# A change to a kernel

A Trainium2 kernel in raw Bass. Each change is traced through the code before it is run; then its result is given, and at the end why.

## The inputs

From the reference program:

~~~python
D_MODEL = 1024
BATCH = 1
SEQ = 1024
DEPTH = 1
N_MEM = 256
A_HEADS = 4
A_HEAD_DIM = 64
A_V_DIM = 2 * A_HEAD_DIM
B_GROUPS = ((128, 1), (512, 4), (2048, 16))
B_HEADS_PER_GROUP = 4
B_HEAD_DIM = 128
C_HEADS = 4
C_HEAD_DIM = 128
N_BRANCHES = 3
BRANCH_WIDTH = 512
D_FF = -(-8 * D_MODEL // (3 * 256)) * 256
Q_BLOCK = 128
EPS = 1e-6
ALIBI_MAX_BIAS = 8.0
A_QK_COLS = A_HEADS * 2 * A_HEAD_DIM
A_V_COLS = A_HEADS * A_V_DIM
B_COLS = len(B_GROUPS) * B_HEADS_PER_GROUP * B_HEAD_DIM
C_Q_COLS = C_HEADS * C_HEAD_DIM
IN_SIZES = (A_QK_COLS, A_QK_COLS, A_V_COLS, B_COLS, B_COLS, B_COLS, C_Q_COLS)
D_IN = sum(IN_SIZES)
DEPTH_2 = 2
MEM_LEN = 256
HEAD_DIM = 64
N_MIX_HEADS = D_MODEL // HEAD_DIM
N_MEM_HEADS = 4
N_TOK_HEADS = N_MIX_HEADS - N_MEM_HEADS
TOK_WIDTH = N_TOK_HEADS * HEAD_DIM
MEM_WIDTH = N_MEM_HEADS * HEAD_DIM
MIX_WIDTH = TOK_WIDTH + MEM_WIDTH
Q_LORA = 384
KV_LORA = 256
QK_NOPE = 64
QK_ROPE = 32
V_DIM = HEAD_DIM
QK_DIM = QK_NOPE + QK_ROPE
CONV_W = 4
def setup_inputs(seed=0):
    out = dict(first_inputs(seed))
    for name, value in second_inputs(seed + 1).items():
        if name != "x":
            out[name + "_2"] = value
    return out
def setup_inputs(seed=0):
    import zlib
    import numpy as np
    out = dict(_drawn_inputs(seed))
    spreads = {}
    factors = {'norm_mix': 3.367,
     'b_gate': 8.0,
     'a_q_norm': 5.952,
     'a_k_norm': 6.366,
     'a_lambda_k1': 8.0,
     'a_lambda_q2': 8.0,
     'a_subln': 6.578,
     'b_q_norm': 8.0,
     'b_k_norm': 8.0,
     'mem_norm': 8.0,
     'c_q_norm': 8.0,
     'c_k_norm': 8.0,
     'norm_ffn': 3.95,
     'mem_2': 3.108,
     'mla_q_norm_2': 8.0,
     'mla_w_uq_2': 2.713,
     'mla_kv_norm_2': 8.0,
     'lru_conv_b_2': 6.271,
     'lru_b_rgate_2': 64.0,
     'lru_b_igate_2': 64.0,
     'w_mem_kv_2': 2.995,
     'ln_g_2': 3.972,
     'ln_b_2': 3.506}
    for name, (base, spread) in spreads.items():
        noise = np.random.default_rng([zlib.crc32(name.encode()), seed]).standard_normal(out[name].shape)
        drawn = base * np.exp(spread * noise) if base else spread * noise
        out[name] = __import__('jax').numpy.asarray(drawn.astype(out[name].dtype))
    for name, factor in factors.items():
        out[name] = (out[name] * factor).astype(out[name].dtype)
    return out
~~~

## The kernel

This version passes the check below. Parts that the changes do not touch are left out, as marked.

~~~python
import math
from contextlib import ExitStack
import numpy as np
import concourse.bass as bass
from concourse import mybir
from concourse.alu_op_type import AluOpType as ALU
F = mybir.dt.float32
R = mybir.dt.float32r
I32 = mybir.dt.int32
ACT = mybir.ActivationFunctionType
AX = mybir.AxisListType
T = 1024
EPS = 1e-6
LAMBDA_INIT = 0.8 - 0.6 * math.exp(-0.3 * 0)
ALPHA = 4.0 ** 0.25
NEG = -1e30
A_TAB = 385
B_TAB = (772, 384, 384)
GATE_ORDER = (0, 2, 1)
# ... lines 20 to 25 stand in the diff
def weight_plan():
    plan, extra = [], {}
    def add(*parts):
        plan.append(list(parts))
    for c in range(4):
# ... lines 31 to 42 left out
            add(("w_in", 0, 8, [(1536 + o, 128), (3072 + o, 128)]))
        add(("w_in", 0, 8, [(4608 + (4 + j) * 128, 128), (4608 + (8 + j) * 128, 128)]))
        if j % 2 == 0:
            add(("w_in", 0, 8, [(4608 + j * 128, 256)]))
    for g in GATE_ORDER:
# ... lines 48 to 55 stand in the diff
        for f in range(f0, f0 + nf):
            add(("w_ffn_gate", 0, 8, [(f * 128, 128)]), ("w_ffn_up", 0, 8, [(f * 128, 128)]))
        for c in range(2):
            add(("w_ffn_down", f0 * 128, nf, [(512 * c, 512)]))
        f0 += nf
# ... lines 61 to 72 left out
    for c in range(4):
        if c >= 2:
            extra[len(plan)] = c - 2
        add(("w_out_2", c % 2 * 512, 4, [(c // 2 * 512, 512)]))
# ... lines 77 to 80 left out
    for c in range(4):
        if c >= 2:
            extra[len(plan)] = c - 2
        add(("w_out_2", 1024 + c % 2 * 512, 4, [(c // 2 * 512, 512)]))
    return plan, extra
# ... lines 86 to 103 left out
        self.full, self.read, self.before = (filled, use), (drained, use), (drained, use - 1)
# ... lines 105 to 113 left out
class Slots:
    def __init__(self, bufs):
        self.bufs, self.free, self.i = bufs, [[] for _ in bufs], 0
    def take(self):
        i = self.i
        self.i = (i + 1) % len(self.bufs)
        return i, self.bufs[i], flat(self.free[i])
def flat(*signals):
    out = []
    for s in signals:
        if isinstance(s, list):
            out += flat(*s)
        elif s is not None:
            out.append(s)
    return out
# ... lines 129 to 145 left out
def build(nc, d):
    plan, extra = weight_plan()
    sizes = [sum(part_size(p) for p in parts) for parts in plan]
# ... lines 149 to 152 left out
    with ctx:
        sems, counted = {}, {}
        def semaphore(name):
# ... lines 156 to 165 left out
        KB = 1024
# ... lines 167 to 171 left out
        assert 512 + 4 * NCOL + 4 * 448 <= 7 * KB, NCOL
# ... lines 173 to 178 left out
        whi = [at(f"whi{i}", [2048], R, SPL + 16 * KB * i) for i in range(2)]
        wlo = [at(f"wlo{i}", [2048], R, SPL + 16 * KB * i + 8 * KB) for i in range(2)]
        hhi = at("hhi", [8, T], R, H)
        hlo = at("hlo", [8, T], R, H + 32 * KB)
        def rest(name, shape, dtype, off):
            n = 4 * int(np.prod(shape))
            assert REST + off + n <= END, (name, REST + off + n - END)
            return at(name, shape, dtype, REST + off)
        every = [(ctx.enter_context(nc.psum_tensor(f"ps{i}", [128, 512], F)), semaphore(f"filled{i}"),
                  semaphore(f"drained{i}"), [0]) for i in range(8)]
# ... lines 189 to 199 left out
        def load(name, dst, src, *after):
            r = Rec()
            r.dst, r.src, r.after, r.landed = dst, src, flat(*after), signal("ld_" + name, 16)
            emit("load", r)
            return r.landed
        def store(name, dst, src, *after):
            r = Rec()
            r.dst, r.src, r.after, r.landed = dst, src, flat(*after), signal("st_" + name, 16)
            emit("store", r)
            return r.landed
        ws = {"loaded": 0, "split": 0, "used": 0}
        raw_free, spl_free, spl_done = [[], []], [[], []], {}
        ring, n = {}, 0
        for i in range(len(plan)):
# ... lines 214 to 220 stand in the diff
            if i >= len(plan):
                return
            ws["loaded"] += 1
            r = Rec()
            r.buf, r.n, r.raw_free = i % 2, sizes[i], flat(raw_free[i % 2])
            r.src = d["W"][starts[i]:starts[i + 1]].rearrange("(p n) -> p n", p=128)
            r.landed = signal(f"raw{i % 2}", 16)
            emit("w_load", r)
        def bufs_of(i):
# ... lines 230 to 242 stand in the diff
                cut = slice(o, min(o + step, n))
                r.raw, r.hi, r.lo, r.free = raw[b][:, cut], h[:, cut], l[:, cut], free
                r.loaded = (semaphore(f"raw{b}"), 16 * (i // 2 + 1))
                r.by_pool = by_pool
                if by_pool:
                    r.lo_done = signal("w_pool")
                else:
                    r.hi_done, r.lo_done = signal("w_hi"), signal("w_lo")
                spl_done[i] = r.lo_done
                emit("w_split", r)
                if o + step >= n:
                    raw_free[b] = [r.lo_done]
                    w_load()
            for o in range(0, n, step):
                w_todo.append((i, lambda o=o: part(o)))
            if w_eager[0]:
                w_pump(i)
        def w_pump(chunk=-1):
            if w_todo and chunk < 0:
# ... lines 262 to 272 stand in the diff
            def __init__(self):
                self.i = ws["used"]
                ws["used"] += 1
                if self.i == 0:
                    w_split()
                w_pump(self.i)
                self.split = spl_done[self.i]
                self.bufs = bufs_of(self.i)
            def part(self, j):
                o = sum(part_size(p) for p in plan[self.i][:j])
                p = plan[self.i][j]
                n = part_size(p)
                return tuple(w[:, o:o + n].rearrange("p (k c) -> p k c", k=p[2]) for w in self.bufs)
            def done(self, full):
                if self.i in ring:
                    spl_free[ring[self.i]] = [full]
                    w_split()
# ... lines 290 to 299 left out
        def split_half(src, scale, k, hf, *free):
            r = Rec()
            cut = sl(512 * hf, 512)
            r.src, r.hi, r.lo, r.scale = src[:, k, cut], hhi[:, k, cut], hlo[:, k, cut], scale
            r.free = flat(*free)
# ... lines 305 to 307 left out
        def mm3(place, out, lhs, rhs, nk, split, *operands, last=True, blocks=None, start=True, stop=True):
# ... lines 309 to 311 left out
            r.split, r.operands = split, flat(*operands)
# ... lines 313 to 316 left out
        def stat(n):
            if st_n[0] + n > 384:
                st_n[0] = 0
            o = st_n[0]
            st_n[0] += n
            return stats[:, o:o + n]
# ... lines 323 to 329 left out
        t_ident = load("ident", ident[:, :], d["ident"])
        t_hn = signal("half_set")
        emit("half_neg")
        def rstd(r, ss, n, summed):
            r.ss, r.ss_n, r.summed, r.rstd = ss, n, summed, signal("rstd")
        def row_sq(r):
            r.summed = signal("row_squared")
            rstd(r, r.ss, r.n, r.summed)
# ... lines 338 to 341 left out
        def row_T(src, t, ready, dst=None, unmix=False):
# ... lines 343 to 347 left out
            nk = src.shape[-1] // 128
            for q0 in range(0, nk, 4):
                nb = min(4, nk - q0)
                r = Rec()
                r.src, r.nb, r.ready, r.place = src[:, q0 * 128:(q0 + nb) * 128], nb, flat(ready), TB.take()
                r.hi, r.lo = hi_t[:, q0:q0 + nb, cut], lo_t[:, q0:q0 + nb, cut]
# ... lines 354 to 360 left out
        mhi = rest("mhi", [8, 256], R, 48 * KB)
        mlo = rest("mlo", [8, 256], R, 56 * KB)
        min_ = [rest(f"min{i}", [T], F, (64 + 4 * i) * KB) for i in range(2)]
        gbm = rest("gbm", [T], F, 72 * KB)
        t_m = [load(f"mem{t}", min_[t][:, :], d["mem"][t * 128:(t + 1) * 128, :]) for t in range(2)]
        t_gbm = load("gbm", gbm[:, :], d["mem_norm_b"])
        w_load()
        t_cols = load("cols", cols[:, :], d["cols"])
        t_x = {t: load(f"x{t}", xin[t][:, :], mixed_rows(d["x"], t)) for t in range(2)}
        t_gb1 = load("gb1", gb1[:, :], d["norm_mix_b"])
        w_load()
        t_x.update({t: load(f"x{t}", xin[t][:, :], mixed_rows(d["x"], t)) for t in range(2, 8)})
        mT = []
        def m_row(t):
            r = Rec()
            r.src, r.junk, r.ss, r.n, r.loaded = min_[t][:, :], sq[:, :], stat(1), T, [t_m[t]]
# ... lines 377 to 385 left out
        w_split()
# ... lines 387 to 391 left out
        def x_row(t):
            r = Rec()
            r.src, r.junk, r.ss, r.n, r.loaded = xin[t][:, :], sq[:, :], stat(1), T, [t_x[t]]
# ... lines 395 to 406 left out
        junk = rest("junk", [64], F, 88 * KB + 512)
# ... lines 408 to 410 left out
        def tok_groups(ch, part, ntok, nk, pair, width, evac, *ready, row_ready=None):
            w = ch.part(part)
            for t in range(ntok):
                p = DB.take()
                mm3(p, p.ps[:, 0:width], views(pair, sl(t * 128, 128)), views(w, slice(0, width)), nk,
                    ch.split, *ready, row_ready(t) if row_ready else None)
# ... lines 417 to 436 left out
        def qk_out(q):
            q.frees = [flat(free) for _, _, free in q.outs]
            emit("qk_out", q)
            q.done(q.turned.read)
        def qk_evac(t, place, dh, outs, done):
# ... lines 442 to 448 left out
            q.sq, q.nb, q.nb_free, q.sq_free = qk_sq[q.z], qk_n[q.z], flat(qk_n_free[q.z]), flat(qk_sq_free[q.z])
            q.scaled = None
            ss = stat(q.nseg)
# ... lines 452 to 455 left out
            rstd(q, ss, dh, signal("qk_summed"))
# ... lines 457 to 470 left out
        def evac(place, dsts, *free):
            r = Rec()
            r.place, r.dsts, r.free = place, dsts, flat(*free)
            emit("evac", r)
            return place.read
        class Att:
# ... lines 477 to 479 left out
            def scores(self, u):
# ... lines 481 to 484 left out
                u.qk_ready = flat(u.ready())
                for comp in u.comps:
                    np_ = len(comp.pieces)
                    mx = stat(np_)
                    o0 = o = comp.col
                    for p, (q, rhs, bias) in enumerate(comp.pieces):
# ... lines 491 to 500 left out
                    x.den = stat(1)
                    x.nm = mx if np_ == 1 else stat(1)
# ... lines 503 to 510 left out
            def combine(self, u):
                if len(u.comps) == 1:
                    return
                r = stat(2)
# ... lines 515 to 535 left out
            def values(self, u):
                u.v_place = self.ob.take()
                u.v_ready = flat(u.vready, u.v_at() if u.v_at else None)
# ... lines 539 to 637 left out
        t_tabA = {0: load("tabA0", atab[0][:, 0:4 * A_TAB], d["tabA"][0], mT[0].full, mT[1].full)}
# ... lines 639 to 685 left out
        bPT = [rest(f"bPT{i}", [1152], F, o) for i, o in enumerate((53 * KB + 512, 58 * KB, 73 * KB))]
# ... lines 687 to 713 left out
        def projV0(j):
# ... lines 715 to 724 left out
            for s in range(2):
                by_tok = bV0[s][:, :, :].rearrange("p x (s r) -> p r (x s)", r=4)
                for hf in range(2):
                    p = DB.take()
                    m = mm3(p, p.ps[:, :], views(w, sl(s * 128, 128)), views(hpair, sl(hf * 512, 512)), 8, ch.split)
# ... lines 730 to 753 left out
        t_tabA[1] = load("tabA1", atab[1][:, 0:4 * A_TAB], d["tabA"][1], c_free)
# ... lines 755 to 761 left out
        def next_table(h):
            if 1 <= h < 3:
                t_tabA[h + 1] = load(f"tabA{h + 1}", atab[(h + 1) % 2][:, 0:4 * A_TAB], d["tabA"][h + 1], a_units[8 * h - 1].exps)
# ... lines 765 to 767 left out
        for h in range(4):
            for qt in range(8):
                q, k, tb = aq[h % 2], ak[h % 2], atab[h % 2]
                res, at_ = key_order(qt)
                cut = slice(qt * 128, (qt + 1) * 128)
                comps = []
                for c in range(2):
                    half = slice(64 * c, 64 * c + 64)
                    pieces = []
                    for p in (0, 2):
                        step = at_[p + 1] - at_[p]
                        bias = tb[:, at_[p]:at_[p] + 2 * step].rearrange("p (g c) -> p g c", g=2)[:, :, 0:256]
                        pieces.append(([q[half, cut]] * 2, [k[half, 256 * x:256 * x + 256] for x in res[p:p + 2]], bias))
                    comps.append(comp(T * c, pieces))
                u = unit(comps, lambda h=h: [a_fin[h], t_tabA[h]], 64 ** -0.5, 8, 128,
                         [aV[:, 2 * x + y, (h % 2) * 128:(h % 2) * 128 + 128] for x in res for y in range(2)], post_norm, fin_T,
# ... lines 784 to 812 left out
        ohi = rest("ohi", [4, T], R, 48 * KB)
        olo = rest("olo", [4, T], R, 64 * KB)
        scr = Slots([rest(f"scr{i}", [512], F, (80 + 2 * i) * KB + 512) for i in range(4)])
        mix_done, mix_rows, gm = {}, {}, {"branch": None}
        def mix_split(hf, *ks):
            for k in ks:
                mix_rows[k, hf] = split_half(mix, 0.5, k, hf, mix_done[k, hf], gm["gate"])
        def gates():
            for g in GATE_ORDER:
                first = g == GATE_ORDER[0]
                def split_out():
                    for c in range(4):
                        r = Rec()
                        r.src, r.hi, r.lo = orw[:, c, :], ohi[:, c, :], olo[:, c, :]
                        r.free = flat(gm["load"], b_read, gm["branch"])
                        r.hi_done, r.lo_done = signal("out_hi"), signal("out_lo")
                        emit("out_split", r)
                    osp[:] = [r.lo_done]
                    if g != GATE_ORDER[-1]:
                        nxt = GATE_ORDER[GATE_ORDER.index(g) + 1]
                        gm["load"] = load(f"out{nxt}", orw[:, :, :], d["outs"][nxt], (t_outA, t_outB, t_outC)[nxt], osp)
# ... lines 834 to 836 left out
                for dd in range(8):
                    if first and dd == 1:
# ... lines 839 to 841 left out
                    for hf in range(2):
# ... lines 843 to 845 left out
                        mm3(r.gate, r.gate.ps[:, :], views(ch.part(0), slice(0, 128)), views(hpair, r.cut), 8, ch.split)
                        r.si, r.t, r.t_free = scr.take()
                        r.bias = hb_gate[:, g * 8 + dd:g * 8 + dd + 1]
# ... lines 849 to 852 left out
                    waiting.append((dd, ch, halves))
                    if first and dd == 0:
                        continue
                    end = g == GATE_ORDER[-1] and dd == 7
                    for dd_, ch, halves in waiting:
                        for hf, r in enumerate(halves):
# ... lines 859 to 861 left out
                            gm["branch"] = mm3(r.branch, r.branch.ps[:, :], views(ch.part(1), slice(0, 128)),
                                               views((ohi, olo), r.cut), 4, ch.split, osp)
                            r.mix, r.first, r.mix_free = mix[:, dd_, r.cut], first, flat(b_free) if first else []
                            r.mixed = r.branch.read if first else signal("mix_added")
                            emit("gate_mix", r)
                            scr.free[r.si] = [r.mixed]
# ... lines 868 to 873 stand in the diff
        attB = Att([x[:, :] for x in bE], [x[:, :] for x in bPT], [x[:, :] for x in bO], SB2, OB)
        for s_ in (attB.E, attB.PT, attB.O):
            s_.free = [list(a_done) for _ in s_.bufs]
        b_free = a_done
        btab_free = a_done
        boT_free = a_done
        for j in range(4):
            t_tab = load(f"tabB{j}", btab[:, :], d["tabB"][j], btab_free)
# ... lines 882 to 908 left out
            def fills():
# ... lines 910 to 915 left out
                else:
                    for i in range(4):
                        scr.free[i] = [b_fin[3], qk_n_free]
                    gm["load"] = load("out0", orw[:, :, :], d["outs"][0], t_outA, units[7].s_full)
# ... lines 920 to 929 left out
        b_read = [u.fin, u.v_full, u.exps[-1], u.s_full]
        b_free = [b_read, t_outB]
        TB = TB_TWO
        DB = DB_ALL
# ... lines 934 to 943 stand in the diff
                if j not in got:
                    got[j] = [Chunk(), Chunk()]
                return got[j]
            return [lambda: pair(0), lambda: pair(1)]
        def row_tiles(chunks, lhs, blocks, add, finish, by_block=False):
            w_eager[0] = True
            def some(t, p, cs_, todo, n):
                nk = 8 // len(cs_)
                for x, ch in enumerate(cs_):
                    got = [b for b in todo if b[1] // nk == x]
                    if got:
                        rhs = tuple((lambda k, w=w: w[:, k % nk, :]) for w in ch.part(0))
                        m = mm3(p, p.ps[:, :], lhs(t), rhs, 0, ch.split,
# ... lines 957 to 959 left out
            def numbered(t):
                return [(i, k, made) for i, (k, made) in enumerate(blocks(t))]
            for t0 in (0, 4):
                for j in range(2):
                    chs = chunks[j]
                    if by_block and not t0 and not j:
                        places = [DB.take() for t in range(4)]
                        n = len(blocks(0))
                        for i in range(n):
                            for t, p in enumerate(places):
                                some(t, p, chs(), numbered(t)[i:i + 1], n)
                        for t, p in enumerate(places):
# ... lines 972 to 985 left out
        def add_rows(name):
            def add(t, j, p):
                r = Rec()
                r.place, r.o, r.before = p, x1[:, t, j * 512:(j + 1) * 512], flat(x1_done[t])
                emit("row_add", r)
                x1_done[t] = p.read
            return add
        mix_split(0, 5, 6, 7)
# ... lines 994 to 1005 stand in the diff
            row_scale(r)
            yield
            p = row_T(xsf[t % 2][:, :], t, r.scaled)
            h_at[t], xsf_free[t % 2] = p.read, p.full
# ... lines 1010 to 1018 stand in the diff
            cut = slice(hf * 512, hf * 512 + 512)
            r.gate = DB.take()
            mm3(r.gate, r.gate.ps[:, :], views(ch.part(0), slice(0, 128)), views(hpair, cut), 8, ch.split, h_at[4 * hf + 3])
            tick()
            r.up = DB.take()
            m = mm3(r.up, r.up.ps[:, :], views(ch.part(1), slice(0, 128)), views(hpair, cut), 8, ch.split)
# ... lines 1025 to 1028 left out
            r.hi, r.lo = fh[:, cut], fl[:, cut]
# ... lines 1030 to 1034 left out
        for nf in FFN_PARTS:
            got = []
            if f0 == 0:
                chs, taken, made = [Chunk(), Chunk()], [strips.take(), strips.take()], [[], []]
                for hf in range(2):
                    for f in range(2):
                        m2 = f_half(chs[f], taken[f][1], taken[f][2], hf, made[f])
# ... lines 1042 to 1048 stand in the diff
                    ch = Chunk()
                    fi, pair, f_free = strips.take()
                    made = []
                    for hf in range(2):
                        m2 = f_half(ch, pair, f_free, hf, made)
# ... lines 1054 to 1060 left out
            def strips_of(t, got=got):
                return [(k, g[3][t // 4]) for k, g in enumerate(got)]
            f0 += nf
            if f0 < 22:
                add = add_rows("ffn")
                for c in range(2):
                    ch = Chunk()
                    for t in range(8):
                        p = DB.take()
                        m = mm3(p, p.ps[:, :], rows_of(t), views(ch.part(0), slice(0, 512)), nf, ch.split, blocks=strips_of(t))
                        add(t, c, p)
                    ch.done(m)
# ... lines 1073 to 1079 stand in the diff
            def x2_row(t):
                x2_st[t] = store("x2", mixed_rows(d["x2"], t), x1[:, t, :], x1_done[t])
# ... lines 1082 to 1089 stand in the diff
            m = row_tiles([lambda: pairs_[0], lambda: pairs_[1]], rows_of, strips_of, add_rows("ffn"), x2_row)
        ffn_done = m
        w_eager[0] = True
        kv = [rest(f"kv{l}", [2, 2, 256], F, (72 + 4 * l) * KB) for l in range(2)]
        kv_tok = [None, None]
        def x2_free():
            return flat(x2_st[7], list(x2_last.values()))
        for l in range(2):
            ch = Chunk()
            for s in range(2):
                p = DB.take()
                m = mm3(p, p.ps[:, 0:256], views(ch.part(0), slice(s * 128, s * 128 + 128)), views((m2h, m2l), slice(0, 256)), 8,
                        ch.split, m2_lo)
# ... lines 1103 to 1108 left out
            drain(tok_groups(ch, 0, 2, 8, (m2h, m2l), 256, ev))
# ... lines 1110 to 1113 left out
        chi = rest("chi", [5, T], R, 32 * KB)
        clo = rest("clo", [5, T], R, 52 * KB)
# ... lines 1116 to 1123 left out
        scr_free = flat(scr.free)
        t_pos = load("pos", pos[:, :], d["pos"], scr_free)
        ang_done, t_rope = signal("angles"), signal("rope")
        rope_free = flat(ffn_done, scr_free)
        emit("rope")
        zt, z_last = {}, []
        def z_row(t):
            rr = []
            for o, n, name in ((0, 384, "q_norm"), (384, 256, "kv_norm")):
                r = Rec()
                r.src, r.junk, r.ss, r.n, r.loaded = z[:, t, o:o + n], jk[:, 0:n], stat(1), n, [zt[t]]
                row_sq(r)
                r.out, r.gain, r.free = r.src, col(name), []
# ... lines 1137 to 1156 left out
        for s in range(2):
            for hf in range(2):
                cut = slice(hf * 512, hf * 512 + 512)
                p = DB.take()
                m = mm3(p, p.ps[:, :], views(ch.part(0), slice(s * 128, s * 128 + 128)), views(hpair, cut), 8, ch.split)
# ... lines 1162 to 1168 left out
        def gate_half_strip(ch, s, w0, hf, *free):
# ... lines 1170 to 1172 left out
            m = mm3(r.place, r.place.ps[:, :], views(ch.part(0), slice(w0, w0 + 128)), views(hpair, cut), 8, ch.split)
            tick()
            r.o, r.free, r.tanh = gT[:, s, cut], flat(*free), signal("g_tanh")
# ... lines 1176 to 1186 left out
        def inh(name, shape, dtype, off):
            assert off + 4 * int(np.prod(shape)) <= 64 * KB
# ... lines 1189 to 1198 left out
        for q0 in (0, 4):
            r = Rec()
            r.q0, r.place, r.free, r.rotated = q0, TB.take(), flat(h_free), kr_done
# ... lines 1202 to 1204 left out
        t_tabM = load("tabM", tabM[:, :], d["tabM"], r.place.full)
# ... lines 1206 to 1208 left out
        def fin_mul(self, u):
            u.f_place = TB.take()
            u.g_ready = flat(g_tok[u.strip])
# ... lines 1212 to 1236 left out
        def set_q(p):
            return flat(h_free, pairs[p - 2][-1].s_full if p >= 2 else None)
        def set_v(p):
            return flat(h_free, pairs[p - 2][-1].v_full if p >= 2 else n_done)
# ... lines 1241 to 1244 left out
        def proj(p):
# ... lines 1246 to 1249 left out
            for t0 in range(0, 8, 2):
                b = DB.take()
                for t in (t0, t0 + 1):
                    mm3(b, b.ps[:, (t - t0) * 192:(t - t0) * 192 + 192], views(qpair, sl(t * 128, 128)),
                        views(ch.part(0), slice(0, 192)), 3, ch.split, c_ready[0], last=t > t0)
# ... lines 1255 to 1259 left out
            for hf in range(2):
                cut = slice(hf * 512, hf * 512 + 512)
                b = DB.take()
                m = mm3(b, b.ps[:, :], views(ch.part(1), slice(0, 128)), views(cpair, cut), 2, ch.split)
                evac(b, [(mkT[z_][s][0:64, cut], b.ps[64 * s:64 * s + 64, :]) for s in range(2)], set_q(p))
                yield
            for t0 in range(0, 8 if p % 2 == 0 else 0, 2):
                b = DB.take()
                for t in (t0, t0 + 1):
                    m = mm3(b, b.ps[:, (t - t0) * 256:(t - t0 + 1) * 256], views(cpair, sl(t * 128, 128)),
                            views(ch.part(2), slice(0, 256)), 2, ch.split, last=t > t0)
# ... lines 1271 to 1275 left out
            for s in range(2):
                for t0 in (0, 4):
                    q = Rec()
                    q.place, q.rotated, q.free = DB.take(), r.done, set_q(p)
                    q.src = [mq[:, t0 + j, s * 96:s * 96 + 96] for j in range(4)]
# ... lines 1281 to 1316 left out
        y_rows = {}
        def y_split(hf, ks, free_of):
            for k in ks:
                y_rows[k, hf] = split_half(gT, 0.5 / ALPHA, k, hf, free_of(k))
        m_steps = attM.steps(us, lag_t=2, fill=fills_m(), fill_n=1, lag_v=2)
        for i, _ in enumerate(m_steps):
            if i - len(us) in (0, 1, 2):
                y_split(0, [i - len(us)], lambda k: [pairs[k][-1].fin, us[-1].s_full, pairs[4][-1].v_full, q_turned[0]])
        c_dead = us[-1].v_full
        m_fin = us[-1].fin
        w_eager[0] = False
# ... lines 1328 to 1341 stand in the diff
                if j == 0:
                    sums[t] = stat(2)
                r.place, r.o, r.sum, r.before = p, res[:, t, j * 512:(j + 1) * 512], sums[t][:, j:j + 1], t_res[t]
# ... lines 1345 to 1351 stand in the diff
                rstd(r, stat(1), T, signal("ln_squared"))
                emit("ln_stats", r)
                yield
                r.done = signal("ln_row")
# ... lines 1356 to 1358 left out
            return row_tiles(chunks, lambda t: views(hpair, sl(t * 128, 128)), lambda t: [(k, y_rows[k, t // 4]) for k in order],
                             add, ln_row, True)
        x1b = rest("x1b", [8, T], F, 32 * KB)
        t_rx2 = {t: load(f"x2b{t}", x1b[:, t, :], d["x2"][t * 128:(t + 1) * 128, :], x2_free(), c_dead) for t in range(8)}
# ... lines 1363 to 1376 left out
        for hf in range(2):
            cut = slice(hf * 512, hf * 512 + 512)
            for s in range(2):
                p = DB.take()
                mq_last = mm3(p, p.ps[:, :], views(chq.part(0), sl(s * 128, 128)), views(hpair, cut), 8, chq.split,
# ... lines 1382 to 1384 left out
            if hf:
                chq.done(mq_last)
                assert not pend
# ... lines 1388 to 1392 left out
        free1 = flat(h1_st[7], list(h1_last.values()))
        up = rest("up", [1028], F, 32 * KB)
        xc, rg, ig, av, tv, hs, gg = [rest(n, [T], F, 36 * KB + 256 + 4 * KB * i)
                                      for i, n in enumerate(("xc", "rg", "ig", "av", "tv", "hs", "gg"))]
        lw = rest("lw", [6, 2, 128], F, 64 * KB + 512)
        lz = rest("lz", [6, 6], F, 88 * KB)
        t_lw = load("lruw", lw[:, :, :, :], d["lruw"], free1, ln_tok[7])
        t_kv1b = load("kv1b", kv[0][:, :, :, :], d["kv1"], t_kv1, c_dead)
        lru_free = flat(free1, ln_tok[7])
# ... lines 1402 to 1405 left out
        lPT = [rest(f"lPT{i}", [256], F, o * KB) for i, o in enumerate((71, 87))]
        lO = [rest(f"lO{i}", [128], F, o) for i, o in enumerate((70 * KB + 512, 88 * KB + 256))]
# ... lines 1408 to 1414 left out
        def dense_half(ch, part, hf):
            p = DB.take()
            m = mm3(p, p.ps[:, :], views(ch.part(part), slice(0, 128)), views(hpair, sl(hf * 512, 512)), 8, ch.split)
# ... lines 1418 to 1434 left out
        for s in range(6):
# ... lines 1436 to 1438 left out
            for hf in range(2):
                r = Rec()
                r.place, m = dense_half(ch, 0, hf)
                r.dst, r.free = up[:, 3 + hf * 512:515 + hf * 512], flat(t_pad, free1)
# ... lines 1443 to 1450 left out
            prev = flat(g_tok[s - 1] if s else free1)
# ... lines 1452 to 1461 left out
            for gi, (dst, bias) in enumerate(((rg, ex), (ig, zq))):
# ... lines 1463 to 1482 left out
        l_dead = flat(mem_us[-1].v_full, m_fin, mem_us[-1].s_full)
        DB = DB_ALL
        t_rh1 = {t: load(f"h1b{t}", x1b[:, t, :], d["h1"][:, t, :], h1_st[7], l_dead) for t in range(8)}
# ... lines 1486 to 1495 left out
        def _(e):
            w = Waits(e, None)
            for kind, r in work:
                if kind == "w_load":
                    w.wait_each(r.raw_free)
                    e.dma_start(raw[r.buf][:, 0:r.n], r.src).then_inc(r.landed[0], 16)
                elif kind in ("load", "store"):
                    w.wait_each(r.after)
                    e.dma_start(r.dst, r.src).then_inc(r.landed[0], 16)
# ... lines 1505 to 1507 left out
        def _(e):
# ... lines 1509 to 1520 left out
            def turn(place, blocks, rows=128):
                for j, b in enumerate(blocks):
                    x = e.transpose(place.ps[0:rows, j * 128:(j + 1) * 128], b, ident[:, :])
                return x
            for kind, r in work:
                if kind == "mm3":
                    w.wait_ge(*r.place.before)
                    w.wait_ge(*r.split)
# ... lines 1529 to 1532 left out
                elif kind == "row_T":
# ... lines 1534 to 1536 left out
                    turn(r.place, [r.src[:, j * 128:(j + 1) * 128] for j in range(r.nb)]).then_inc(r.place.full[0], 1)
# ... lines 1538 to 1545 left out
                elif kind == "score":
                    w.wait_ge(*r.place.before)
                    w.wait_each(r.u.qk_ready)
                    qs, ks = (r.q, r.rhs) if isinstance(r.q, list) else ([r.q], [r.rhs])
                    o = 0
                    for q, k in zip(qs, ks):
# ... lines 1552 to 1575 left out
                elif kind == "mq_turn":
                    w.wait_ge(*r.place.before)
                    w.wait_ge(*r.rotated)
                    turn(r.place, r.src, 96).then_inc(r.place.full[0], 1)
# ... lines 1580 to 1585 left out
        def _(e):
            w = Waits(e, semaphore("act_step"))
            for kind, r in work:
                if kind == "w_split" and not r.by_pool:
                    w.wait_ge(*w.last)
                    w.wait_ge(*r.loaded)
                    w.wait_each(r.free)
                    e.activation(r.hi, r.raw, ACT.Copy).then_inc(w.sig(r.hi_done), 1)
                elif kind == "row_sq":
                    w.wait_ge(*w.last)
                    w.wait_each(r.loaded)
                    e.activation(r.junk, r.src, ACT.Square, accum_out=r.ss).then_inc(w.sig(r.summed), 1)
                elif kind == "row_T":
# ... lines 1599 to 1601 left out
                    e.activation(r.hi, pv, ACT.Copy).then_inc(w.sig(r.hi_done), 1)
# ... lines 1603 to 1611 left out
                elif kind == "qk_out":
                    w.wait_ge(*r.turned.full)
                    w.wait_ge(*t_cols)
                    for x, (dst, gain, _) in enumerate(r.outs):
# ... lines 1616 to 1620 left out
                elif kind == "evac":
                    w.wait_ge(*r.place.full)
                    w.wait_each(r.free)
                    for x, (dst, src) in enumerate(r.dsts):
# ... lines 1625 to 1642 left out
                elif kind == "post_norm":
# ... lines 1644 to 1647 left out
                    e.activation(r.o, r.v_place.ps[:, 0:128], ACT.Square, scale=r.r0, accum_out=r.ss).then_inc(w.sig(r.summed), 1)
# ... lines 1649 to 1657 left out
                elif kind == "out_split":
                    w.wait_ge(*w.last)
                    w.wait_each(r.free)
                    e.activation(r.hi, r.src, ACT.Copy).then_inc(w.sig(r.hi_done), 1)
# ... lines 1662 to 1666 left out
                elif kind == "rows_split":
                    w.wait_ge(*w.last)
                    w.wait_each(r.free)
                    e.activation(r.hi, r.src, ACT.Copy, scale=r.scale).then_inc(w.sig(r.hi_done), 1)
                elif kind == "silu":
# ... lines 1672 to 1678 left out
                    e.activation(r.hi, r.t[:, :], ACT.Copy, scale=0.5).then_inc(w.sig(r.hi_done), 1)
                elif kind == "m2_split":
                    w.wait_ge(*w.last)
                    w.wait_ge(*t_m2)
                    e.activation(m2h[:, :, :], m2r[:, :, :], ACT.Copy).then_inc(w.sig(m2_hi), 1)
# ... lines 1684 to 1707 left out
                elif kind == "ln_stats":
# ... lines 1709 to 1711 left out
                    e.activation(lsq[:, :], r.r, ACT.Square, bias=r.sum0, accum_out=r.ss).then_inc(w.sig(r.summed), 1)
# ... lines 1713 to 1733 left out
        def _(e):
# ... lines 1735 to 1738 left out
            def lo_of(r, src):
                e.tensor_tensor(r.lo, src, r.hi.bitcast(F), ALU.subtract).then_inc(w.sig(r.lo_done), 1)
# ... lines 1741 to 1794 left out
            for kind, r in work:
# ... lines 1796 to 1799 left out
                elif kind == "row_scale":
# ... lines 1801 to 1803 left out
                    e.scalar_tensor_tensor(r.out, r.src, r.ss, r.gain, ALU.mult, ALU.mult).then_inc(w.sig(r.scaled), 1)
                elif kind == "row_T":
# ... lines 1806 to 1808 left out
                    e.tensor_tensor(r.lo, pv, r.hi.bitcast(F), ALU.subtract).then_inc(w.sig(r.place.read), 1)
# ... lines 1810 to 1828 left out
                elif kind == "qk_sq":
                    w.wait_ge(*w.last)
                    w.wait_ge(*r.squared)
                    e.tensor_reduce(r.ss, r.sq.rearrange("p (s c) -> p s c", c=r.dh), AX.X, ALU.add).then_inc(w.sig(r.summed), 1)
# ... lines 1833 to 1838 left out
                elif kind == "score":
                    u = r.u
                    src, out = r.place.ps[:, 0:r.n], r.out
# ... lines 1842 to 1846 left out
                    else:
                        w.wait_each(u.btok)
                        if isinstance(r.q, list):
                            src, out = [a.rearrange("p (g c) -> p g c", g=len(r.q)) for a in (src, out)]
# ... lines 1851 to 1882 left out
                elif kind == "post_norm":
                    w.wait_ge(*w.last)
                    w.wait_ge(*r.rstd)
                    e.tensor_scalar(r.o, r.v_place.ps[:, 0:128], r.r0, r.ss, ALU.mult, ALU.mult).then_inc(w.sig(r.v_place.read), 1)
# ... lines 1887 to 1923 left out
                elif kind == "m2_split":
                    w.wait_ge(*w.last)
                    w.wait_ge(*m2_hi)
                    e.tensor_tensor(m2l[:, :, :], m2r[:, :, :], m2h[:, :, :].bitcast(F), ALU.subtract).then_inc(w.sig(m2_lo), 1)
# ... lines 1928 to 1956 left out
                elif kind == "ln_stats":
# ... lines 1958 to 1960 left out
                    w.wait_each(r.loaded)
                    w.wait_each(r.free)
                    inner(lambda: e.scalar_tensor_tensor(lcen[:, :], r.r, r.sum0, r.g, ALU.add, ALU.mult))
                elif kind == "ln_apply":
                    w.wait_ge(*r.rstd)
                    w.wait_ge(*w.last)
                    e.scalar_tensor_tensor(r.r, lcen[:, :], r.ss, r.b, ALU.mult, ALU.add).then_inc(w.sig(r.done), 1)
# ... lines 1968 to 1993 left out
        def _(e):
            w = Waits(e, semaphore("pool_step"))
            for kind, r in work:
                if kind == "half_neg":
                    e.memset(half_neg, -0.5).then_inc(w.sig(t_hn), 1)
                elif kind == "w_split" and r.by_pool:
                    w.wait_ge(*w.last)
                    w.wait_ge(*r.loaded)
                    w.wait_each(r.free)
                    e.tensor_copy(r.hi, r.raw).then_inc(w.inner(), 1)
                    w.wait_ge(*w.last)
                    e.tensor_tensor(r.lo, r.raw, r.hi.bitcast(F), ALU.subtract).then_inc(w.sig(r.lo_done), 1)
                elif kind in ("row_sq", "qk_sq", "post_norm", "ln_stats"):
# ... lines 2007 to 2009 left out
                    e.tensor_scalar(r.ss, r.ss, 1.0 / r.ss_n, EPS, ALU.mult, ALU.add).then_inc(w.inner(), 1)
                    w.wait_ge(*w.last)
                    w.wait_ge(*t_hn)
                    e.tensor_tensor(r.ss, r.ss, half_neg[:, 0:n], ALU.pow).then_inc(w.sig(r.rstd), 1)
# ... lines 2014 to 2017 left out
def tables():
# ... lines 2019 to 2024 left out
    for j in range(4):
        row = []
        for g in range(3):
            c = np.arange(B_TAB[g])[None, :]
            if g == 0:
                dd = c - 131 - 4 * p
                ok = np.abs(dd) <= 64
            else:
                sub = c - 128 - p
                dd = 4 * sub
# ... lines 2035 to 2097 left out
~~~

## The check

Each version is built for the chip and then run in the instruction-level simulator with its race detector on. The run must end, and the outputs must be finite and agree with the reference within bounds. A version can fail by a data race, a semaphore race, a deadlock, NaN or inf, wrong values, a read of memory that it has not written, or a refusal by the build. The simulator fills memory that was never written with NaN and refuses most reads of bytes that still belong to an earlier tile.

## Change 1, to the kernel above

~~~diff
--- before.py
+++ after.py
@@ -20,6 +20,7 @@
 SPLIT_PARTS = 2
 POOL_PARTS = 4
 POOL_FROM = 5
+POOL_ROWS = (("w_out_2", 1024), ("w_out_2", 1536))
 POOL_SPLITS = ("w_in", "mla_w_uq_2", "lru_w_in_2")
 FFN_PARTS = (2, 4, 4, 4, 4, 4)
 TWO_PI_PARTS = (6.28125, 0.0019340515136718750, 1.2556351e-06)
@@ -48,8 +49,8 @@
         for d in range(8):
             add(("w_gate", 0, 8, [(g * 1024 + d * 128, 128)]), ("w_branch", g * 512, 4, [(d * 128, 128)]))
     for c in range(4):
-        if c >= 2:
-            extra[len(plan)] = c - 2
+        if c % 2:
+            extra[len(plan)] = c // 2
         add(("w_out", c % 2 * 512, 4, [(c // 2 * 512, 512)]))
     f0 = 0
     for nf in FFN_PARTS:
@@ -214,7 +215,7 @@
             if i not in extra:
                 ring[i] = n % 2
                 n += 1
-        extra_bufs, extra_free = [], []
+        extra_bufs, extra_free = [None, None], [[], []]
         w_todo, w_eager = [], [False]
         def w_load():
             i = ws["loaded"]
@@ -230,13 +231,13 @@
             return extra_bufs[extra[i]] if i in extra else (whi[ring[i]], wlo[ring[i]])
         def w_split():
             i = ws["split"]
-            if i >= len(plan) or (i in extra and not extra_bufs):
+            if i >= len(plan) or (i in extra and not extra_bufs[extra[i]]):
                 return
             ws["split"] += 1
             b, n = i % 2, sizes[i]
-            free = flat(extra_free) if i in extra else flat(spl_free[ring[i]])
+            free = flat(extra_free[extra[i]]) if i in extra else flat(spl_free[ring[i]])
             h, l = bufs_of(i)
-            by_pool = i >= POOL_FROM and plan[i][0][0] in POOL_SPLITS
+            by_pool = i >= POOL_FROM and plan[i][0][0] in POOL_SPLITS or plan[i][0][:2] in POOL_ROWS
             step = -(-n // (POOL_PARTS if by_pool else SPLIT_PARTS) // 32) * 32
             def part(o):
                 r = Rec()
@@ -262,11 +263,10 @@
                 w_todo.pop(0)[1]()
             while w_todo and w_todo[0][0] <= chunk:
                 w_todo.pop(0)[1]()
-        def open_extra(name, offs, *free):
-            extra_bufs[:] = [(rest(f"xhi_{name}{i}", [2048], R, o), rest(f"xlo_{name}{i}", [2048], R, o + 8 * KB))
-                             for i, o in enumerate(offs)]
-            extra_free[:] = flat(*free)
-            w_split()
+        def open_extra(name, x, hi, lo, *free):
+            extra_bufs[x] = (rest(f"xhi_{name}{x}", [2048], R, hi), rest(f"xlo_{name}{x}", [2048], R, lo))
+            extra_free[x] = flat(*free)
+            assert extra[ws["split"]] == x
             w_split()
             w_pump(ws["split"])
         class Chunk:
@@ -868,6 +868,8 @@
                             mix_done[dd_, hf] = r.mixed
                         ch.done(gm["branch"])
                     waiting = []
+                    if g == GATE_ORDER[-1] and dd == 6:
+                        open_extra("w_out", 0, 0, 8 * KB, osp)
         osp = []
         gate_gen = gates()
         TB = TB_THREE
@@ -934,10 +936,6 @@
         drain(gate_gen)
         x1 = rest("x1", [8, T], F, 48 * KB)
         t_x1 = {t: load(f"xb{t}", x1[:, t, :], mixed_rows(d["x"], t), osp, gm["branch"]) for t in range(8)}
-        gbf = rest("gbf", [T], F, 0)
-        xsf = [rest(f"xsf{i}", [T], F, (4 + 4 * i) * KB) for i in range(2)]
-        sqf = rest("sqf", [T], F, 12 * KB)
-        t_gbf = load("gbf", gbf[:, :], d["norm_ffn_b"], osp)
         def four_chunks():
             got = {}
             def pair(j):
@@ -994,12 +992,17 @@
         chunks = four_chunks()
         chunks[0]()
         mix_split(1, *range(8))
-        open_extra("w_out", (16 * KB, 32 * KB), [mix_rows[k, hf] for k in range(8) for hf in range(2)])
+        open_extra("w_out", 1, 16 * KB, 24 * KB, [mix_rows[k, hf] for k in range(4) for hf in range(2)])
+        mix_read = [mix_rows[k, hf] for k in range(4, 8) for hf in range(2)]
+        gbf = rest("gbf", [T], F, 32 * KB)
+        xsf = [rest(f"xsf{i}", [T], F, (36 + 4 * i) * KB) for i in range(2)]
+        sqf = rest("sqf", [T], F, 44 * KB)
+        t_gbf = load("gbf", gbf[:, :], d["norm_ffn_b"], mix_read)
         x1_done, h_at = dict(t_x1), {}
         xsf_free = [None, None]
         def norm_row(t):
             r = Rec()
-            r.src, r.junk, r.ss, r.n, r.loaded = x1[:, t, :], sqf[:, :], stat(1), T, flat(x1_done[t], osp)
+            r.src, r.junk, r.ss, r.n, r.loaded = x1[:, t, :], sqf[:, :], stat(1), T, flat(x1_done[t], mix_read)
             row_sq(r)
             yield
             r.out, r.gain, r.free = xsf[t % 2][:, :], gbf[:, :], flat(t_gbf, xsf_free[t % 2])
@@ -1010,9 +1013,8 @@
         x_last = row_tiles(chunks, lambda t: views(hpair, sl(t * 128, 128)),
                            lambda t: [(k, mix_rows[k, t // 4]) for k in range(8)], add_rows("x1"), norm_row, True)
         strips = Slots([(rest(f"fhi{i}", [T], R, 8 * i * KB), rest(f"flo{i}", [T], R, (8 * i + 4) * KB)) for i in range(6)])
-        for i in range(2, 6):
+        for i in range(4):
             strips.free[i] = [x_last]
-        strips.i = 2
         def f_half(ch, strip, f_free, hf, made):
             fh, fl = strip
             r = Rec()
@@ -1042,7 +1044,7 @@
                         if hf:
                             chs[f].done(m2)
                 got = [(taken[f][0], *taken[f][1], made[f]) for f in range(2)]
-                for i in range(2):
+                for i in range(4, 6):
                     strips.free[i] = flat(h_at[7], xsf_free)
             else:
                 for f in range(nf):
@@ -1073,7 +1075,7 @@
                 for g in got:
                     strips.free[g[0]] = [m]
                 if f0 == 18:
-                    m2r = rest("m2r", [8, 256], F, 0)
+                    m2r = rest("m2r", [8, 256], F, 32 * KB)
                     t_m2 = load("mem2", m2r[:, :, :], d["mem2T"], m)
                 continue
             x2_st, x2_last = {}, {}
@@ -1082,8 +1084,8 @@
                 yield
                 p = row_T(x1[:, t, :], t, x1_done[t], unmix=True)
                 h_at[t], x2_last[t] = p.read, p.full
-            m2l = rest("m2l", [8, 256], R, 0)
-            m2h = rest("m2h", [8, 256], R, 8 * KB)
+            m2l = rest("m2l", [8, 256], R, 32 * KB)
+            m2h = rest("m2h", [8, 256], R, 40 * KB)
             m2_hi, m2_lo = signal("m2_hi"), signal("m2_lo")
             emit("m2_split")
             pairs_ = [[Chunk()], [Chunk()]]
@@ -1328,14 +1330,16 @@
         DB = DB_ALL
         lng = rest("lng", [T], F, 64 * KB)
         lnb = rest("lnb", [T], F, 68 * KB)
-        lsq = rest("lsq", [T], F, 76 * KB)
-        lcen = rest("lcen", [T], F, 80 * KB)
+        lsq = rest("lsq", [T], F, 16 * KB)
+        lcen = rest("lcen", [T], F, 20 * KB)
         def out_ln(layer, res, t_res, order, free, after):
             t_g = load(f"lng{layer}", lng[:, :], d["ln_g_b"][layer], free)
             t_b = load(f"lnb{layer}", lnb[:, :], d["ln_b_b"][layer], free)
             chunks = four_chunks()
             chunks[0]()
-            open_extra(f"ln{layer}", (0, 16 * KB), [y_rows[k, hf] for k in range(8) for hf in range(2)])
+            read = lambda *ks: [y_rows[k, hf] for k in ks for hf in range(2)]
+            open_extra(f"ln{layer}", 0, 0, 8 * KB, read(0, 1, 2, 3))
+            open_extra(f"ln{layer}", 1, 24 * KB, 76 * KB, read(6, 7), free)
             sums = {}
             def add(t, j, p):
                 r = Rec()
@@ -1345,7 +1349,7 @@
                 emit("ln_add", r)
             def ln_row(t):
                 r = Rec()
-                r.r, r.sum0, r.sum1, r.free = res[:, t, :], sums[t][:, 0:1], sums[t][:, 1:2], flat(free)
+                r.r, r.sum0, r.sum1, r.free = res[:, t, :], sums[t][:, 0:1], sums[t][:, 1:2], read(4, 5)
                 r.mean = signal("ln_mean")
                 r.g, r.b = lng[:, :], lnb[:, :]
                 r.loaded = [t_g, t_b]
~~~

### Trace

1. The hunks, in order.
 - `POOL_ROWS` is new and names the `w_out_2` row offsets 1024 and 1536.
 - In the plan, `w_out` extras move from c=2,3 to c=1,3, as extra indices 0,1. `w_out_2` keeps c=2,3.
 - `extra_bufs` and `extra_free` become per index. `w_split` tests one index and selects the Pool for `POOL_ROWS`.
 - `open_extra` opens one buffer pair, asserts the index and splits once.
 - `gates` opens extra 0 at REST 0..16 KB after dd=6 of the last g.
 - `gbf`/`xsf`/`sqf` move from 0..16 to 32..48 KB and wait on `mix_read`. Extra 1 goes to 16..32 KB.
 - Strips start at 0, and the free lists swap: 0..3 get `x_last`, 4..5 get the norm rows.
 - `m2r`, `m2l` move to 32 KB and `m2h` to 40 KB.
 - `lsq`/`lcen` move to 16 and 20 KB. The ln extras are 0/8 KB and 24/76 KB, and `r.free` becomes `read(4, 5)`.

2. Split counter. Let G be the first gate chunk, so the gate chunks are G..G+23 and `w_out` is G+24..G+27. The split pointer runs two ahead of the finished chunks: one `w_split()` in Chunk 0, one printed before the x rows, then one per `done`. After dd=6 (G+22) is done, G+24 has been split and the pointer is G+25, which is c=1. `assert extra[ws["split"]] == x` holds with x=0. The open moves the pointer to G+26. `done` of G+23 splits G+26 (c=2). The pointer is then G+27, c=3, extra 1, and the second open asserts 1. No `w_split` is called on an unopened extra in between.

3. Ring parity. Let G+22 use ring a and G+23 ring b. Then c=0 takes a and c=2 takes b, each waiting on the `spl_free` that the matching `done` has just set. `c0.done` splits ffn0 into a, and `c2.done` splits ffn1 into b. `done` on an extra does nothing. The lead of two is kept.

4. Could the early pump stall? `w_pump(ws["split"])` emits the splits of G+24 and G+25 in that order. Each final part emits the load two ahead, so the load of G+25 is in the sync list after G+23's split and before its own. Every wait names a signal emitted earlier, so no cycle forms.

5. Extra 0 at 0..16 KB. The former occupant is `orw`: the old `gbf` load and `sqf` write at these bytes were guarded by `osp`. `osp` is the last `out_split` lo signal, and lo waits for hi. `if g != GATE_ORDER[-1]` prevents another load of `orw` in the last g. The split waits `osp`. Does `osp` already belong to the last g at dd=6? `split_out` is defined at that g's head and its matmuls wait on `osp`; the call line is left out, but the branch matmuls of dd=0..6 need its output.

6. Extra 1 and the norm buffers. `mix` is 32 KB, and the old extras covered 16..48 KB after all `mix_rows`, so row k is at 16+4k KB. Hi 16..24 and lo 24..32 are rows 0..3, which is what is waited on. 32..48 is rows 4..7, matching `mix_read`. `sqf` waits through `r.loaded`. `xsf` waits through `t_gbf`, whose DMA follows `mix_read`. The lo signal implies both reads of `mix`.

7. Strips. Parts 2,4,4,4,4,4 take 0,1 | 2..5 | 0..3 | 4,5,0,1 | 2..5 | 0..3. Strips 0..3 overlay the two extras, and `x_last` is the last matmul of the row tiles; the Trainium skill's TensorE page says matmuls complete in program order. Strips 4,5 overlay `gbf`, `xsf` and `sqf`. Their free lists are set after part one and before their first take. `h_at[7]` follows the last scale, and `xsf_free` holds the last two transposes. While rows 4..7 are still being normalised, only strips 0,1 are written.

8. `m2`. At f0 == 18 the finished part used strips 2..5 and the last one uses 0..3, so 32..48 KB is idle after `m`, which the load waits on. `m2h` follows `t_m2`, and `m2l` overwrites `m2r` after `m2_hi`. Next occupant: does `chi` at 32..52 KB overwrite `m2` too soon? The kv matmuls are emitted before its rows. Its writer waits for a transpose issued later on TensorE, and completion there is in order. `rope_free` holds only `ffn_done` and `scr_free`. Its placements are left out, so an overlap with 32..48 KB can neither be shown nor excluded.

9. The ln block. The old extras filled 0..32 KB after all `y_rows`, so `gT` row k is at 4k KB. Extra 0 (0..16) waits for rows 0..3. Extra 1 hi (24..32) waits for 6,7, and its lo at 76..84 KB waits `free`, the condition that guarded old `lsq`/`lcen` on the same bytes. `lsq` and `lcen` at 16..24 KB are rows 4,5, matched by `read(4, 5)`. VectorE waits `r.free`. ScalarE's wait lines are left out, but it squares with the mean, which comes after VectorE's adds and so after the row splits in its stream. The largest address, 84 KB, was already in use.

10. Index order for `w_out_2`: extras c=2,3 map to 0,1. The preceding `done` calls split c=0,1, so the two opens assert 0 and then 1. Stale buffers from `w_out` would matter only if `w_split` ran early, and the count excludes it. Tensor names such as `xhi_ln00` and `xhi_ln10` differ.

11. After ln layer 0, can a later write hit `lcen` while rows are pending? `gT` strips 4,5 are rewritten late in the s loop. Its chain runs through `free1`, which includes the last row's store and transposes. The `mq` destination is not printed, yet it must outlive the strips and so cannot share `gT` rows 4,5.

12. Pool splits. `plan[i][0][:2]` is `("w_out_2", 1024)` or `("w_out_2", 1536)`. n=2048 gives four parts of 512. The Pool touches SBUF only, waits on `w.last` between copy and subtract, and signals `w_pool`, which both PE and the raw reload await. All its waits were emitted earlier.

13. Weighing. No certain fault is found. The riskiest new access is `m2l`/`m2h` under the later `chi`, closed by the transpose's `place.full` on TensorE. The unseen `rope` placement and the `mq` placement are the residual race risks. The forecast is a pass.

Verdict before the run: it passes the check (chance of passing: 77 in 100).

### Result

The version passed the check.

## Why change 1 passed

A near version failed with a data race:

~~~text
RaceCondition: Single-core race (core 0)
WRITE(fhi0_154) without proper synchronization with prior op WRITE(m2r_166) that updates s_ld_mem2 to 16, but this WRITE only waited on s_ld_mem2 >= 0. The prior op is SDMA packets on HWDGE queue of SP (qSPDynamicHW) engines 0,1,2,3,4,5,6,7,8,9,10,11,12,13,14,15 (#139 on engine 0).
Prior Instruction I-529 :  SP DMACopy wait:S[s_filled1]>=144 out=[dt.float32@m2r_166_set:[[2048, 128], [1, 2048]]] in=[dt.float32@in_mem2T_set:[[2048, 128], [1, 2048]]] queue=qSPDynamicHW mode=Copy oob_is_err=True cce_op=AluOpType.bypass single_packet=False ant_dge_precooked=True  update:S[s_ld_mem2]+=16
[cut]
~~~

From that version to this one:

~~~diff
--- before.py
+++ after.py
@@ -1076,5 +1076,5 @@
                     strips.free[g[0]] = [m]
                 if f0 == 18:
-                    m2r = rest("m2r", [8, 256], F, 0)
+                    m2r = rest("m2r", [8, 256], F, 32 * KB)
                     t_m2 = load("mem2", m2r[:, :, :], d["mem2T"], m)
                 continue
@@ -1085,6 +1085,6 @@
                 p = row_T(x1[:, t, :], t, x1_done[t], unmix=True)
                 h_at[t], x2_last[t] = p.read, p.full
-            m2l = rest("m2l", [8, 256], R, 0)
-            m2h = rest("m2h", [8, 256], R, 8 * KB)
+            m2l = rest("m2l", [8, 256], R, 32 * KB)
+            m2h = rest("m2h", [8, 256], R, 40 * KB)
             m2_hi, m2_lo = signal("m2_hi"), signal("m2_lo")
             emit("m2_split")
~~~

The place most easily broken is the `mem2T` staging tile against the strip ring. `FFN_PARTS = (2, 4, 4, 4, 4, 4)` and a ring of six from index 0 give the parts strips 0,1 | 2..5 | 0..3 | 4,5,0,1 | 2..5 | 0..3. The load is emitted at `f0 == 18`, after the fifth part, and waits only for that part's last matmul `m`. The sixth part then writes strips 0..3, which are REST 0..32 KB. `m2r` at 32 KB takes 32..40 KB, strip 4, and `m2h` at 40 KB takes strip 5; the last part uses neither, and `m` covers their last reads.

The near version had `m2r` at 0, the bytes of `fhi0` and `flo0`. Its message names that pair: `WRITE(fhi0_154)` against `WRITE(m2r_166)`, where the strip write "only waited on s_ld_mem2 >= 0". The strip's free list holds an earlier matmul and knows nothing of the load. The old code began at `strips.i = 2`, so its last part used 2..5 and left strips 0,1 to `m2r` and `m2h`; removing that line rotated the ring. The rule comes from the code and the message: an SP DMA write and a later engine write to the same bytes need a wait that shows the load complete, such as one on the load's semaphore.

On a chip. No chip run of this version is shown, and a pass in the simulator leaves that open.

The trace in hindsight. The forecast was right. Step 8 decided it, on step 7's recounted strip sequence: the last part uses 0..3, so 32..48 KB is idle. Steps 5, 8, 9 and 11 rested partly on left-out lines: the call of `split_out`, the `rope` placements, ScalarE's waits in `ln_stats`, and the `mq` destination. Step 13 ranked `m2l`/`m2h` under `chi` as riskiest; the near run shows the sharper risk was `m2r` under the last part's strips, which step 8 had closed. The pass settles the `rope` and `mq` doubts for the simulator.

To carry over. When a change moves the start index of a rotating buffer ring, recount which slots each later user takes, and check every tile overlaid on a slot assumed idle, as with `m2r` on strip 4 and `m2h` on strip 5.
